# A change to a kernel

A Trainium2 kernel in raw Bass. Each change is traced through the code before it is run; then its result is given, and at the end why.

## The inputs

From the reference program:

~~~python
D_MODEL = 1024
BATCH = 1
SEQ = 256
DEPTH = 1
HEAD_DIM = 64
DA_HEADS = 4
DA_QK = DA_HEADS * 2 * HEAD_DIM
DA_V = DA_HEADS * 2 * HEAD_DIM
NA_HEADS = 8
NA_W = NA_HEADS * HEAD_DIM
GRID_W = 64
NA_ROWS = 8
NA_COLS = 16
Q_BLOCK = 128
D_FF = int(math.ceil(8 * D_MODEL / 3 / 256) * 256)
IN_COLS = 2 * DA_QK + DA_V + 3 * NA_W + 2 * D_MODEL
EPS = 1e-6
NEG = -1e30
MLA_HEADS = 8
MLA_NOPE_DIM = 64
MLA_ROPE_DIM = 32
MLA_QK_DIM = MLA_NOPE_DIM + MLA_ROPE_DIM
MLA_V_DIM = 64
MLA_WIDTH = MLA_HEADS * MLA_V_DIM
MLA_Q_RANK = 384
MLA_KV_RANK = 256
ROPE_THETA = 10000.0
GLA_HEADS = 4
GLA_DV = D_MODEL // 2
GLA_DK = GLA_DV // 2
GLA_HEAD_K = GLA_DK // GLA_HEADS
GLA_HEAD_V = GLA_DV // GLA_HEADS
GLA_GATE_RANK = 16
GLA_GATE_TAU = 16.0
GLA_CHUNK = 64
D_FF_2 = -(-8 * D_MODEL // (3 * 256)) * 256
NORM_EPS = 1e-6
IN_SIZES = (MLA_Q_RANK, MLA_KV_RANK, MLA_ROPE_DIM,
            GLA_DK, GLA_DK, GLA_DV, GLA_GATE_RANK, GLA_DV,
            D_MODEL, D_MODEL)
def setup_inputs(seed=0):
    out = dict(first_inputs(seed))
    for name, value in second_inputs(seed + 1).items():
        if name != "x":
            out[name + "_2"] = value
    return out
def setup_inputs(seed=0):
    import zlib
    import numpy as np
    out = dict(_drawn_inputs(seed))
    spreads = {}
    factors = {'subln_w': 3.056,
     'rpb': 2.714,
     'post_mix_w': 2.982,
     'pre_ffn_w': 3.124,
     'post_ffn_w': 4.538,
     'ln_mix_2': 6.456,
     'mla_norm_cq_2': 8.0,
     'mla_norm_ckv_2': 8.0,
     'gla_b_gate_2': 6.942,
     'gla_norm_2': 8.0,
     'ln_ffn_2': 16.566,
     'final_norm_2': 8.075}
    for name, (base, spread) in spreads.items():
        noise = np.random.default_rng([zlib.crc32(name.encode()), seed]).standard_normal(out[name].shape)
        drawn = base * np.exp(spread * noise) if base else spread * noise
        out[name] = __import__('jax').numpy.asarray(drawn.astype(out[name].dtype))
    for name, factor in factors.items():
        out[name] = (out[name] * factor).astype(out[name].dtype)
    return out
~~~

## The kernel

This version passes the check below. Parts that the changes do not touch are left out, as marked.

~~~python
import math
from contextlib import ExitStack
import concourse.bass as bass
from concourse import mybir
F32 = mybir.dt.float32
F32R = mybir.dt.float32r
I32 = mybir.dt.int32
U32 = mybir.dt.uint32
ALU = mybir.AluOpType
ACT = mybir.ActivationFunctionType
AX = mybir.AxisListType
P = 128
SEQ = 256
TOKS = SEQ // P
D = 1024
KD = D // P
D_FF = 2816
KF = D_FF // P
EPS = 1e-6
FAR = 1e30
BIG = 3e38
DA_HEADS, NA_HEADS, HD = 4, 8, 64
GRID, NA_ROWS, NA_COLS = 64, 8, 16
RPB_ROW, RPB_HEAD = 2 * NA_COLS - 1, (2 * NA_ROWS - 1) * (2 * NA_COLS - 1)
MLA_H, NOPE, ROPE, MLA_QK, MLA_V = 8, 64, 32, 96, 64
Q_RANK, KV_RANK = 384, 256
GLA_H, GLA_DK, GLA_DV, GLA_CHUNK = 4, 64, 128, 64
LEVELS = (32, 16, 8, 4, 2, 1)
RING = 9
LAG = 3
SUPER = [
    ("qk_a", ("w_in",), KD, ((0, 0, 512, 0), (0, 512, 512, 512))),
    ("v_a_q_b", ("w_in",), KD, ((0, 1024, 512, 0), (0, 1536, 512, 512))),
    ("k_b_v_b", ("w_in",), KD, ((0, 2048, 512, 0), (0, 2560, 512, 512))),
    ("gate_a", ("w_in",), KD, ((0, 3072, 512, 0), (0, 3584, 512, 512))),
# ... lines 36 to 57 left out
SC = {s[0]: s for s in SUPER}
FIRST, UNITS = {}, []
# ... lines 60 to 62 left out
def timeline(last=None):
    out = []
    def do(*step):
        return ("do",) + step
    def mm(name, group, tasks=(), lead=0, every=1):
        n = SC[name][2]
        items = [("mm", name, t, kt) for g in range(0, n, group) for t in range(TOKS)
                 for kt in range(g, min(g + group, n))]
        left = list(tasks)
        for i, it in enumerate(items):
            out.append(it)
            if it[3] == n - 1:
                out.append(("take", name, it[2]))
            if left and i >= lead and (i - lead) % every == 0:
                out.extend(left.pop(0))
        for rest in left:
            out.extend(rest)
    def whole(name, t, inside=None, behind=6):
        for kt in range(SC[name][2]):
            out.append(("mm", name, t, kt))
            if inside and kt == behind:
                out.append(inside)
        out.append(("take", name, t))
    def ffn(up, down, tag, nxt):
        whole(f"{up}0", 0, do("norm_turn", tag, 1), 6)
        whole(f"{up}0", 1, do("ffn_turn", f"{up}0", 0), 4)
        for j in range(1, 5):
            name = f"{up}{j}"
            mm(name, 4, [[do("ffn_turn", f"{up}{j - 1}", 1)], [do("ffn_turn", name, 0)]], 4, 11)
        whole(f"{up}5", 0, do("ffn_turn", f"{up}4", 1), 4)
        whole(f"{up}5", 1, do("ffn_turn", f"{up}5", 0), 6)
        tail = KF - KD
        for g in range(0, tail, 4):
            for t in range(TOKS):
                for kt in range(g, min(g + 4, tail)):
                    out.append(("mm", down, t, kt))
                    if (t, kt) == (0, 3):
                        out.append(do("ffn_turn", f"{up}5", 1))
        for t in range(TOKS):
            for kt in range(tail, KF):
                out.append(("mm", down, t, kt))
                if nxt and (t, kt) == (1, KF - 2):
                    out.append(do("norm_turn", nxt, 0))
            if nxt and t == 1:
                out.append(("ahead", FIRST[down] + KF + 5))
            out.append(("take", down, t))
    out.append(do("first_norm", 0))
    out.append(("ahead", 1))
    out.append(do("norm_turn", "mix", 0))
    out.append(do("first_norm", 1))
    whole("qk_a", 0, do("norm_turn", "mix", 1), 3)
    whole("qk_a", 1, do("setup"), 1)
    mm("v_a_q_b", 2, [[do("qk_a_turn", 0)], [do("qk_a_turn", 1)]], 1, 4)
    q = [[] for _ in range(24)]
    q[0].append(do("q_b_turn", 0))
    q[1].append(do("q_b_turn", 1))
    q[9].append(do("k_b_turn", 0))
    q[10].append(do("k_b_turn", 1))
    for i in range(8):
        q[i].append(do("score", "da", i))
        q[i + 1].append(do("combine", i))
        q[i + 2].append(do("turn_p", "da", i))
        q[i + 3].append(do("pv", "da", i))
        if i % 4 == 3:
            q[i + 4].append(do("da_norm", i // 4))
            q[i + 5].append(do("da_heads", i // 4))
            q[i + 6].append(do("turn_y", "da", i // 4))
    for i in range(8):
        q[10 + i].append(do("score", "na", i))
        q[12 + i].append(do("turn_p", "na", i))
        q[13 + i].append(do("pv", "na", i))
        if i % 4 == 3:
            q[14 + i].append(do("head_norm", "na", i // 4))
            q[15 + i].append(do("turn_y", "na", i // 4))
    FIRST_OF = ("da_norm", "head_norm", "score", "pv", "turn_p", "combine", "da_heads", "turn_y")
    order = lambda slot: sorted(slot, key=lambda st: FIRST_OF.index(st[1]) if st[1] in FIRST_OF else -1)
    q = [order(slot) for slot in q]
    mm("k_b_v_b", 1, q[0:8], 1, 2)
    mm("gate_a", 1, q[8:16], 1, 2)
    mm("gate_b", 1, q[16:24], 1, 2)
    mm("branch_a", 4)
    whole("branch_b", 0)
    whole("branch_b", 1, do("norm_turn", "merged", 0), 2)
    whole("out", 0, do("norm_turn", "merged", 1), 3)
    whole("out", 1, do("norm_turn", "ffn", 0), 6)
    ffn("up", "down", "ffn", None if last == 1 else "mix2")
    if last == 1:
        return out
    whole("latent", 0, do("norm_turn", "mix2", 1), 6)
    whole("latent", 1)
    mm("gla_qkv", 4, [[do("latent_turn", 0)], [do("latent_turn", 1)]], 4, 4)
    mm("gla_og", 4, [[do("gla_qk_turn", 0)], [do("gla_qk_turn", 1)]], 4, 4)
    g = [[] for _ in range(13)]
    g[0] = [do("gate_lr_turn", 0)]
# ... lines 157 to 165 left out
    g[12].append(do("gla_state"))
    mm("gate_a2", 1, g[0:8], 1, 2)
    mm("uq", 1, g[8:11], 1, 2)
    mm("ukv", 1, g[11:13], 1, 2)
    m = [[] for _ in range(16)]
    m[0] = [do("gla_output", 0), do("gla_output", 1)]
# ... lines 172 to 181 left out
    m = m[0:3] + [order(slot) for slot in m[3:]]
    mm("gate_b2", 1, m[0:8], 1, 2)
    mm("gla_o", 1, m[8:16], 0, 1)
    whole("mla_o", 0)
    whole("mla_o", 1, do("norm_turn", "merged2", 0), 2)
    whole("out2", 0, do("norm_turn", "merged2", 1), 3)
    whole("out2", 1, do("norm_turn", "ffn2", 0), 6)
    ffn("up2", "down2", "ffn2", None)
    return out
def program(nc, known, last, ins, out):
# ... lines 192 to 194 left out
    with ctx:
        def tick(name, key=None, by=1):
            if name not in sems:
                sems[name] = ctx.enter_context(nc.semaphore(name))
            counts[name] = counts.get(name, 0) + by
            marks[name, key] = counts[name]
            return sems[name], by
        def at(name, key=None):
            if name not in sems:
                sems[name] = ctx.enter_context(nc.semaphore(name))
            return sems[name], known.get((name, key), 1) if known else 1
        def last_of(name):
            return sems[name], counts[name]
        def sb(name, shape, dtype=F32, scope=ctx):
            return scope.enter_context(nc.sbuf_tensor(name, shape, dtype))
        hi = sb("weights_high", [P, RING, 1024], F32R)
        with ExitStack() as s:
            raw = sb("weights_raw", [P, RING, 1024], F32, s)
        lo = sb("weights_low", [P, RING, 1024], F32R)
        row = sb("row", [P, TOKS, D])
        hT = [sb("h_high", [P, KD, SEQ], F32R), sb("h_low", [P, KD, SEQ], F32R)]
        yT = [sb("y_high", [P, KD, SEQ], F32R), sb("y_low", [P, KD, SEQ], F32R)]
        gain = sb("gain", [P, 2, D])
        ident = sb("ident", [P, P])
        stats = sb("stats", [P, 256])
        half = sb("minus_half", [P, 4])
        lam = sb("lambda", [P, 4])
        pos_i = sb("positions", [P, TOKS], I32)
        pos_f = sb("positions_f", [P, TOKS])
        inv = sb("inverse_period", [P, 16])
# ... lines 225 to 230 left out
        after = sb("sum_after", [P, P])
        lmask = sb("level_mask", [P, 7, GLA_CHUNK])
        def sb1(name, shape, dtype=F32):
            return sb(name, shape, dtype, att1)
        with ExitStack() as att1:
# ... lines 236 to 244 left out
            gates1 = sb1("gates_1", [P, 2, TOKS, D])
            lam_in = sb1("lambda_in", [P, 4, HD])
            sub_w = sb1("subln_bc", [P, P])
            dist = sb1("distance", [P, TOKS, SEQ])
            nbias = sb1("minus_bias", [P, NA_HEADS, 6, GRID])
        x = sb("x", [P, TOKS, D])
        with ExitStack() as s:
# ... lines 252 to 259 left out
            ED = sb("level_decay", [P, 512], F32, s)
            QE = sb("level_q", [P, 2, SEQ], F32, s)
            gz, KE = QE, gl
            AC = sb("gla_attn_parts", [P, 2, 4, GLA_CHUNK], F32, s)
            AT = sb("gla_attn_T", [P, TOKS, 2, 2, 2, GLA_CHUNK], F32, s)
            dchunk = sb("chunk_decay", [P, 2, 4], F32, s)
            ST = sb("gla_states", [P, 3, 2, GLA_DV], F32, s)
# ... lines 267 to 291 left out
        acc = ctx.enter_context(nc.psum_tensor("acc", [P, 4, 512], F32))
        aux = [ctx.enter_context(nc.psum_tensor(f"aux{i}", [P, 512], F32)) for i in range(4)]
        def acc_of(t):
            return acc[:, 2 * t:2 * t + 2, :]
        free_col = [0]
        cols = {}
        def stat(key, n=1):
            if key not in cols:
                cols[key] = free_col[0]
                free_col[0] += n
                assert free_col[0] <= 256
            return stats[:, cols[key]:cols[key] + n]
        def operand(name, kt):
            if name in ("branch_a", "mla_o"):
                return yT, kt
            if name in ("branch_b", "gla_o"):
                return yT, 4 + kt
            if name == "uq":
                return yT, kt
            if name == "ukv":
                return yT, 3 + kt
            if name in ("down", "down2"):
                return (yT, kt) if kt < KD else (fT, kt - KD)
            return hT, kt
        OPERAND_READY = {"qk_a": "mix", "branch_a": "y_da", "branch_b": "y_na", "out": "merged", "up0": "ffn",
# ... lines 317 to 319 left out
        for st in steps:
            used_before.append(n_used)
            if st[0] == "mm" and st[2] == TOKS - 1:
                n_used += 1
        n_units = n_used
        def ahead_of(i):
            _, name, _, kt = steps[i]
            return max(used_before[i] + RING - LAG, FIRST[name] + kt + 2)
        names = [s_[0] for s_ in SUPER if FIRST[s_[0]] < n_units]
        def slot_free(u):
            name, kt = UNITS[u]
            return ("mm_done", (name, TOKS - 1)) if kt == SC[name][2] - 1 else ("weights_used", u)
        def unit_width(name):
            return sum(p_[2] for p_ in SC[name][3])
        def att_q(kind, hb, i):
            qt, n = divmod(i, 4)
            s_ = slice(qt * P, qt * P + P)
            if kind == "mla":
                return qmT[:, 2 * n + hb, s_]
            return (qaT if kind == "da" else qbT)[:, hb, n, s_]
        def att_k(kind, hb, i):
            qt, n = divmod(i, 4)
            if kind == "mla":
                return kmT[:, 2 * n + hb, 0:(qt + 1) * P]
            return (kaT if kind == "da" else kbT)[:, n, :]
        def att_keys(kind, i):
            return (i // 4 + 1) * P if kind == "mla" else SEQ
        probs = {"da": T1, "na": T1, "mla": T2}
        probs_T = {"da": PT1, "na": PT1, "mla": PT2}
        block = ctx.enter_context(nc.Block())
        @block.sync
        def _(sp):
            dram = ins
            def load_x(t):
                sp.dma_start(x[:, t, :], dram["x"][0, t * P:(t + 1) * P, :]).then_inc(*tick(f"x_loaded{t}", None, 16))
            def bc(ap, n=P):
                return ap.to_broadcast([n, ap.shape[-1]]) if ap.shape[0] == 1 else ap
            def load_small(dst, src, key):
                sp.dma_start(dst, src).then_inc(*tick("small_loaded", key, 16))
            def weights(u):
                name, kt = UNITS[u]
                slot = u % RING
                if u >= RING:
                    sp.wait_ge(*at(*slot_free(u - RING)))
                for m, c, w, d in SC[name][3]:
                    src = dram[SC[name][1][m]][0, kt * P:(kt + 1) * P, c:c + w]
                    sp.dma_start(raw[:, slot, d:d + w], src).then_inc(*tick(f"raw_loaded{slot}", u, 16))
            load_x(0)
            sp.dma_start(gain[:, 0, :], bc(dram["pre_mix_w"])).then_inc(*tick("gain0", "mix", 16))
            weights(0)
            load_x(1)
            for u in range(1, RING):
                weights(u)
            sp.dma_start(gain[:, 1, :], bc(dram["post_mix_w"])).then_inc(*tick("gain1", "out", 16))
            for n, name in enumerate(("lambda_q1", "lambda_k1", "lambda_q2", "lambda_k2")):
                load_small(lam_in[:, n, :], bc(dram[name]), name)
            load_small(sub_w[:, :], bc(dram["subln_w"]), "subln_w")
            for t in range(TOKS):
                load_small(pos_i[:, t:t + 1], dram["positions_2"][:, t * P:(t + 1) * P].rearrange("a p -> p a"),
                           "positions")
            flat = gates1.rearrange("p g t d -> p (g t d)")
            for r in range(2):
                for h in range(NA_HEADS):
                    src = bass.AP(tensor=dram["rpb"].tensor,
                                  offset=h * RPB_HEAD + (5 - r) * RPB_ROW + NA_COLS - 1 - (GRID - 1),
                                  ap=[[1, GRID], [RPB_ROW, 6], [1, GRID]])
                    dst = flat[r * GRID:(r + 1) * GRID, h * 6 * GRID:(h + 1) * 6 * GRID]
                    sp.dma_start(dst.rearrange("p (t j) -> p t j", t=6), src)\
                        .then_inc(*tick("bias_loaded", (r, h), 16))
            for u in range(RING, n_units):
                weights(u)
                if u == FIRST["gate_b"] + 4:
                    sp.wait_ge(*at("scored", ("da", 7)))
                    for t in range(TOKS):
                        sp.dma_start(x[:, t, :], dram["x"][0, t * P:(t + 1) * P, :])\
                            .then_inc(*tick("x_again", None, 16))
                if u == FIRST["up0"] + 4 and last != 1:
                    sp.wait_ge(*at("merged", ("merged", 1)))
                    for key, dst, src in (("cq", cq_w, bc(dram["mla_norm_cq_2"])),
                                          ("ckv", ckv_w, bc(dram["mla_norm_ckv_2"])),
                                          ("gln", gln_w, bc(dram["gla_norm_2"])),
                                          ("gb", gb_w, bc(dram["gla_b_gate_2"])),
                                          ("gate2", wg2, dram["gla_w_gate2_2"][0])):
                        sp.dma_start(dst[:, :], src).then_inc(*tick("small2_loaded", None, 16))
                if u == 20:
                    sp.wait_ge(*at("pool", "bias_masked"))
                    for g in range(2):
                        for t in range(TOKS):
                            sp.dma_start(gates1[:, g, t, :], bc(dram["b_gate"][:, g * D:(g + 1) * D]))\
                                .then_inc(*tick("gate_bias", None, 16))
            for t in range(TOKS):
                if last == 1:
                    sp.wait_ge(*at("residual", ("down", t)))
                    src = x[:, t, :]
                else:
                    sp.wait_ge(*at("normed", ("final", t)))
                    src = row[:, t, :]
                sp.dma_start(out[0, t * P:(t + 1) * P, :], src).then_inc(*tick("stored", t, 16))
            sp.wait_ge(*at("stored", TOKS - 1))
        @block.scalar
        def _(act):
            split = [0]
            def advance(n):
                while split[0] < min(n, n_units):
                    u = split[0]
                    w = unit_width(UNITS[u][0])
                    act.wait_ge(*at(f"raw_loaded{u % RING}", u))
                    nc.scalar.activation(hi[:, u % RING, 0:w], raw[:, u % RING, 0:w], ACT.Copy)\
                        .then_inc(*tick("high_ready", u))
                    split[0] += 1
            def turned_high(key, bank, n, dst, kt0, t, scale=1.0):
                act.wait_ge(*at("turned", key))
                nc.scalar.activation(dst[0][:, kt0:kt0 + n, t * P:(t + 1) * P],
                                     aux[bank][:, 0:n * P].rearrange("p (k s) -> p k s", k=n), ACT.Copy,
                                     scale=scale).then_inc(*tick("turned_high", key))
            def sum_squares(src, junk, key):
                nc.scalar.activation(junk, src, ACT.Square, accum_out=stat(("ss", key))).then_inc(
                    *tick("sumsq", key))
            def pre_norm(tag, t):
                sum_squares(x[:, t, :], row[:, t, :], (tag, t))
            def take(name, t):
                a0, a1 = acc[:, 2 * t, :], acc[:, 2 * t + 1, :]
                if name not in ("branch_a", "branch_b", "gla_o", "mla_o", "out2", "down2"):
                    act.wait_ge(*at("mm_done", (name, t)))
                if name == "qk_a":
                    nc.scalar.activation(row[:, t, :].rearrange("p (b c) -> p b c", b=2), acc_of(t), ACT.Copy)\
                        .then_inc(*tick("acc_act", (name, t)))
                elif name in ("v_a_q_b", "k_b_v_b"):
                    act.wait_ge(*at("turned", ("qk_a", t, 1) if name == "v_a_q_b" else ("q_b", t)))
                    nc.scalar.activation(row[:, t, 0:512], a1 if name == "v_a_q_b" else a0, ACT.Copy)\
                        .then_inc(*tick("acc_act", (name, t)))
                elif name in ("gate_a", "gate_b"):
# ... lines 452 to 491 left out
            def step(kind, *a):
                if kind == "first_norm":
                    act.wait_ge(*at(f"x_loaded{a[0]}"))
                    pre_norm("mix", a[0])
                elif kind == "setup":
                    act.wait_ge(*at("vec", "sin_args"))
                    nc.scalar.activation(sin[:, :, :], sin[:, :, :], ACT.Sin)
# ... lines 499 to 503 left out
                elif kind == "norm_turn":
# ... lines 505 to 508 left out
                    if t == TOKS - 1:
                        for n, table in enumerate((GAIN0, GAIN1)):
                            if tag in table:
                                key, src = table[tag]
                                src = ins[src]
                                src = src if len(src.shape) == 2 else src.rearrange("(a n) -> a n", a=1)
                                act.dma_start(gain[:, n, :], src.to_broadcast([P, D]))\
                                    .then_inc(*tick(f"gain{n}", key, 16))
                elif kind == "qk_a_turn":
                    t, = a
                    act.wait_ge(*at("turned", ("qk_a", t, 1)))
                    nc.scalar.activation(kaT[:, :, t * P:(t + 1) * P],
                                         aux[2 * t + 1][:, :].rearrange("p (k s) -> p k s", k=4), ACT.Copy)\
                        .then_inc(*tick("turned_out", ("k_a", t)))
                elif kind == "q_b_turn":
                    t, = a
                    act.wait_ge(*at("turned", ("q_b", t)))
                    for hb in range(2):
                        s = slice(hb * HD, hb * HD + HD)
                        i = nc.scalar.activation(qbT[s, hb, :, t * P:(t + 1) * P],
                                                 aux[2][s, :].rearrange("p (k s) -> p k s", k=4),
                                                 ACT.Copy, scale=-HD ** -0.5)
                    i.then_inc(*tick("turned_out", ("q_b", t)))
                elif kind == "k_b_turn":
# ... lines 533 to 537 left out
                elif kind == "score":
                    kind, i = a
                    n = att_keys(kind, i)
                    T = probs[kind]
                    act.wait_ge(*at("logits", (kind, i)))
                    for hb in range(2):
                        j = nc.scalar.activation(T[:, i % 2, hb * 256:hb * 256 + n], T[:, i % 2, hb * 256:hb * 256 + n],
                                                 ACT.Exp, scale=-1.0, bias=stat(("min", kind, i), 2)[:, hb:hb + 1],
                                                 accum_out=stat(("sum", kind, i // 4), 8)[
                                                     :, 2 * (i % 4) + hb:2 * (i % 4) + hb + 1])
                        j.then_inc(*tick("probs", (kind, i)))
# ... lines 549 to 640 left out
        def _(pe):
            reader = {}
            acc_reader = {}
            def operand_key(tag, t):
                if tag.startswith("y_"):
                    return ("y", tag[2:], t)
                return (tag, t, 1)
            def into(bank):
                if bank in reader:
                    pe.wait_ge(*at(*reader[bank]))
            def turn(key, bank, tiles, read):
                into(bank)
                for n, src in enumerate(tiles):
                    w = src.shape[-1]
                    i = nc.tensor.transpose(aux[bank][0:w, n * P:(n + 1) * P], src, ident[:, :])
                i.then_inc(*tick("turned", key))
                reader[bank] = read
            def slices(ap, n):
                return [ap[:, k * P:(k + 1) * P] for k in range(n)]
            ACC_READ = {"qk_a": ("acc_act",), "v_a_q_b": ("acc_act", "acc_vec"), "k_b_v_b": ("acc_act", "acc_vec"),
# ... lines 661 to 690 left out
            def step(kind, *a):
                if kind == "norm_turn":
                    tag, t = a
                    src = ("merged", (tag, t)) if tag.startswith("merged") else ("normed", (tag, t))
                    pe.wait_ge(*at(*src))
                    for b in range(2):
                        turn((tag, t, b), 2 * t + b, slices(row[:, t, 512 * b:512 * b + 512], 4),
                             ("turned_low", (tag, t, b)))
                elif kind == "qk_a_turn":
                    t, = a
                    pe.wait_ge(*at("acc_act", ("qk_a", t)))
                    for b, r in ((0, ("vec", ("q_a", t))), (1, ("turned_out", ("k_a", t)))):
                        turn(("qk_a", t, b), 2 * t + b, slices(row[:, t, 512 * b:512 * b + 512], 4), r)
                elif kind in ("q_b_turn", "k_b_turn"):
                    t, = a
                    pe.wait_ge(*at("acc_act", ("v_a_q_b" if kind == "q_b_turn" else "k_b_v_b", t)))
                    turn((kind[:3], t), 2, slices(row[:, t, 0:512], 4), ("turned_out", (kind[:3], t)))
                elif kind == "score":
# ... lines 709 to 725 left out
                elif kind == "turn_p":
                    kind, i = a
                    T = probs[kind]
# ... lines 729 to 878 left out
        def _(dve):
            split = [0]
            def advance(n):
                while split[0] < min(n, n_units):
                    u = split[0]
                    w = unit_width(UNITS[u][0])
                    dve.wait_ge(*at("high_ready", u))
                    nc.vector.tensor_tensor(lo[:, u % RING, 0:w], raw[:, u % RING, 0:w],
                                            hi[:, u % RING, 0:w].bitcast(F32), ALU.subtract)\
                        .then_inc(*tick("low_ready", u))
                    split[0] += 1
            def then(i):
                i.then_inc(*tick("vec_chain"))
                dve.wait_ge(*last_of("vec_chain"))
            def signal(i, name, key, wait=False):
                i.then_inc(*tick(name, key))
                if wait:
                    dve.wait_ge(*last_of(name))
            def turned_low(key, bank, n, dst, kt0, t, scale=1.0):
                dve.wait_ge(*at("turned_high", key))
                s = slice(t * P, (t + 1) * P)
                nc.vector.scalar_tensor_tensor(dst[1][:, kt0:kt0 + n, s],
                                               aux[bank][:, 0:n * P].rearrange("p (k s) -> p k s", k=n), scale,
                                               dst[0][:, kt0:kt0 + n, s].bitcast(F32), ALU.mult, ALU.subtract)\
                    .then_inc(*tick("turned_low", key))
            def normed(tag, t, g):
                dve.wait_ge(*at("rstd", (tag, t)))
                dve.wait_ge(*at(f"gain{g}", tag))
                nc.vector.scalar_tensor_tensor(row[:, t, :], x[:, t, :], stat(("rstd", (tag, t))), gain[:, g, :],
                                               ALU.mult, ALU.mult).then_inc(*tick("normed", (tag, t)))
            def bcast(ap, n):
                return ap.rearrange("p (k o) -> p k o", o=1).to_broadcast([P, ap.shape[1], n])
            def take(name, t):
# ... lines 912 to 939 left out
                elif name in ("out", "down"):
                    dve.wait_ge(*at("rstd", ("post_" + name, t)))
                    dve.wait_ge(*at("gain1", name))
                    signal(nc.vector.scalar_tensor_tensor(two(row[:, t, :]), acc_of(t),
                                                          stat(("rstd", ("post_" + name, t))), two(gain[:, 1, :]),
# ... lines 945 to 981 left out
                elif name == "uq":
# ... lines 983 to 987 left out
                    A = rt[:, 0, :, :, :].rearrange("p h a d -> p h (a d)")
                    B = rt[:, 1, :, :, :].rearrange("p h a d -> p h (a d)")
# ... lines 990 to 1006 left out
            def step(kind, *a):
# ... lines 1008 to 1016 left out
                elif kind == "qk_a_turn":
                    t, = a
                    dve.wait_ge(*at("turned", ("qk_a", t, 0)))
                    for c in range(2):
                        s = slice(c * HD, c * HD + HD)
                        i = nc.vector.tensor_tensor(
                            qaT[s, c, :, t * P:(t + 1) * P], aux[2 * t][s, :].rearrange("p (k s) -> p k s", k=4),
                            stat("q_scale", 4)[s, :].rearrange("p (k o) -> p k o", o=1).to_broadcast([HD, 4, P]),
                            ALU.mult)
                    signal(i, "vec", ("q_a", t))
                elif kind == "score":
                    kind, i = a
                    qt, n = divmod(i, 4)
                    T = probs[kind]
# ... lines 1031 to 1040 left out
                    for hb in range(2):
# ... lines 1042 to 1048 left out
                        nc.vector.tensor_tensor_reduce(
                            out=T[:, i % 2, hb * 256:hb * 256 + keys], in0=aux[i % 2][:, hb * 256:hb * 256 + keys],
                            in1=add, scale=scale, scalar=BIG, op0=ALU.add, op1=ALU.min,
                            accum_out=stat(("min", kind, i), 2)[:, hb:hb + 1]).then_inc(*tick("logits", (kind, i)))
                elif kind == "combine":
                    i, = a
                    T = T1[:, i % 2, :]
                    dve.wait_ge(*at("probs", ("da", i)))
                    if i == 0:
                        dve.wait_ge(*at("vec", "lambda"))
                    r = stat(("rsum", i), 2)
                    c = 2 * (i % 4)
                    then(nc.vector.reciprocal(r, stat(("sum", "da", i // 4), 8)[:, c:c + 2]))
                    then(nc.vector.tensor_scalar(r[:, 1:2], r[:, 1:2], lam[:, 2:3], None, ALU.mult))
                    then(nc.vector.tensor_scalar(T[:, 256:512], T[:, 256:512], r[:, 1:2], None, ALU.mult))
                    signal(nc.vector.scalar_tensor_tensor(T[:, 0:256], T[:, 0:256], r[:, 0:1], T[:, 256:512],
                                                          ALU.mult, ALU.subtract), "vec", ("combined", i))
                elif kind == "da_norm":
                    qt, = a
                    dve.wait_ge(*at("act", ("da_sq", qt)))
                    signal(nc.vector.tensor_reduce(stat(("ss", ("da", qt)), 4),
                                                   ob1.rearrange("p (h d) -> p h d", h=4), AX.X, ALU.add),
                           "sumsq_vec", ("da", qt))
                elif kind == "da_heads":
# ... lines 1073 to 1075 left out
                    signal(nc.vector.tensor_tensor(o, row[:, qt, 512:1024].rearrange("p (h d) -> p h d", h=4),
                                                   bcast(stat(("rstd", ("da", qt)), 4), P), ALU.mult),
                           "vec", ("heads", "da", qt), True)
                    signal(nc.vector.tensor_tensor(o, o, sub_w.rearrange("p (o d) -> p o d", o=1)
                                                   .to_broadcast([P, 4, P]), ALU.mult), "vec", ("y", "da", qt))
                elif kind == "head_norm":
                    kind, qt = a
                    dve.wait_ge(*at("pv_done", (kind, 4 * qt + 3)))
                    if kind == "na":
                        dve.wait_ge(*at("turned", ("y", "da", 1) if qt == 0 else ("y", "na", 0)))
                    r = stat(("sum", kind, qt), 8)
                    then(nc.vector.reciprocal(r, r))
                    o = ob1[:, :] if kind == "na" else ob2[:, qt, :]
                    i = nc.vector.tensor_tensor(o.rearrange("p (h d) -> p h d", h=8),
                                                aux[3].rearrange("p (h d) -> p h d", h=8), bcast(r, HD), ALU.mult)
                    i.then_inc(*tick("vec", ("heads", kind, qt)))
                    marks["vec", ("y", kind, qt)] = counts["vec"]
# ... lines 1093 to 1142 left out
                        dve.wait_ge(*at("pool", "level_masks"))
                    else:
                        dve.wait_ge(*at("vec", ("level", n - 1)))
                    for hb in range(2):
                        i = nc.vector.copy_predicated(
                            AC[:, hb, :, :],
                            lmask[:, n, :].bitcast(U32).rearrange("p (o j) -> p o j", o=1)
                            .to_broadcast([P, 4, GLA_CHUNK]),
                            aux[2 * (n % 2) + hb][:, 0:256].rearrange("p (k i) -> p k i", k=4))
                        i.then_inc(*tick("vec", ("level", n)))
                elif kind == "gla_state":
                    dve.wait_ge(*at("gla_done", "state"))
                    dve.wait_ge(*at("act", "dchunk"))
                    then(nc.vector.tensor_copy(ST[:, 0, :, :].rearrange("p f e -> p (f e)"), aux[2][:, 0:256]))
                    for c, b, col in ((1, 3, 0), (2, 2, 256)):
                        for f in range(2):
                            i = nc.vector.scalar_tensor_tensor(
                                ST[:, c, f, :], ST[:, c - 1, f, :], dchunk[:, f, c:c + 1],
                                aux[b][:, col + f * P:col + f * P + P], ALU.mult, ALU.add)
                            signal(i, "vec", "states", c == 1)
                elif kind == "gla_output":
                    t, = a
                    dve.wait_ge(*at("act", ("gla_sq", t)))
                    o = ob2[:, t, :].rearrange("p (h d) -> p h d", h=4)
                    signal(nc.vector.tensor_reduce(stat(("ss", ("gla", t)), 4), o, AX.X, ALU.add),
                           "sumsq_vec", ("gla", t))
                    dve.wait_ge(*at("rstd", ("gla", t)))
                    signal(nc.vector.tensor_tensor(o, aux[t].rearrange("p (h d) -> p h d", h=4),
                                                   bcast(stat(("rstd", ("gla", t)), 4), P), ALU.mult),
                           "vec", ("gla_heads", t))
            def setup():
                for i in range(16):
                    m = nc.vector.memset(inv[:, i:i + 1], 1.0 / (10000.0 ** (i / 16)))
                for n in range(4):
                    m = nc.vector.memset(stat("q_scale", 4)[:, n:n + 1], -HD ** -0.5 * 4.0 ** (n + 1))
                then(m)
                dve.wait_ge(*at("small_loaded", "positions"))
                then(nc.vector.tensor_copy(pos_f[:, :], pos_i[:, :]))
                for t in range(TOKS):
                    m = nc.vector.tensor_scalar(angle[:, t, :], inv[:, :], pos_f[:, t:t + 1], None, ALU.mult)
                then(m)
                magic = 1.5 * 2.0 ** 23
                then(nc.vector.tensor_scalar(turns[:, :, :], angle[:, :, :], 1 / (2 * math.pi), magic, ALU.mult, ALU.add))
                then(nc.vector.tensor_scalar(turns[:, :, :], turns[:, :, :], -magic, None, ALU.add))
                c1, c2 = 6.28125, 0.0019350051879882812
                c3 = 2 * math.pi - c1 - c2
                then(nc.vector.scalar_tensor_tensor(sin[:, :, :], turns[:, :, :], -c1, angle[:, :, :], ALU.mult, ALU.add))
                then(nc.vector.scalar_tensor_tensor(sin[:, :, :], turns[:, :, :], -c2, sin[:, :, :], ALU.mult, ALU.add))
                then(nc.vector.scalar_tensor_tensor(sin[:, :, :], turns[:, :, :], -c3, sin[:, :, :], ALU.mult, ALU.add))
                then(nc.vector.tensor_scalar(sin[:, :, :], sin[:, :, :], math.pi - 1e-6, -math.pi + 1e-6,
                                             ALU.min, ALU.max))
                then(nc.vector.scalar_tensor_tensor(angle[:, :, :], sin[:, :, :], -1.0, sin[:, :, :], ALU.mult, ALU.max))
                signal(nc.vector.tensor_scalar(angle[:, :, :], angle[:, :, :], -1.0, math.pi / 2, ALU.mult, ALU.add),
                       "vec", "sin_args")
                for n in range(2):
                    m = nc.vector.tensor_tensor_reduce(out=lam_in[:, 2 * n, :], in0=lam_in[:, 2 * n, :],
                                                       in1=lam_in[:, 2 * n + 1, :], scale=1.0, scalar=0.0, op0=ALU.mult,
                                                       op1=ALU.add, accum_out=lam[:, n:n + 1])
                    signal(m, "vec", "lambda_dots")
                nc.vector.tensor_scalar(sub_w[:, :], sub_w[:, :], 0.8, None, ALU.mult)
                dve.wait_ge(*at("pool", "iota"))
                nc.vector.scalar_tensor_tensor(dist[:, :, :], dist[:, :, :], -1.0, dist[:, :, :], ALU.mult, ALU.max)
                dve.wait_ge(*at("act", "lambda_exp"))
                then(nc.vector.tensor_tensor(lam[:, 2:3], lam[:, 0:1], lam[:, 1:2], ALU.subtract))
                signal(nc.vector.tensor_scalar(lam[:, 2:3], lam[:, 2:3], 0.8 - 0.6, None, ALU.add), "vec", "lambda", True)
            for i, st in enumerate(steps):
                if st[0] == "mm":
                    advance(ahead_of(i))
                elif st[0] == "take":
                    take(*st[1:])
                elif st[0] == "ahead":
                    advance(st[1])
                else:
                    step(*st[1:])
        @block.gpsimd
        def _(pool):
            g = nc.gpsimd
            def then(i):
                i.then_inc(*tick("pool_chain"))
                pool.wait_ge(*last_of("pool_chain"))
            def done(i, name, key):
                i.then_inc(*tick(name, key))
                pool.wait_ge(*last_of(name))
            def rstd(sem, key, n, width=1):
                pool.wait_ge(*at(sem, key))
                ms = stat(("ms", key), width)
                then(g.tensor_scalar(ms, stat(("ss", key), width), 1.0 / n, EPS, ALU.mult, ALU.add))
                done(g.tensor_tensor(stat(("rstd", key), width), ms, half[:, 0:width], ALU.pow), "rstd", key)
            def take(name, t):
                if name in ("out", "down"):
                    rstd("sumsq", ("post_" + name, t), D)
                elif name == "latent":
                    rstd("sumsq", ("cq", t), Q_RANK)
                    rstd("sumsq", ("ckv", t), KV_RANK)
                elif name == "gla_og":
                    pool.wait_ge(*at("acc_vec", (name, t)))
                    pool.wait_ge(*at("vec", "gln"))
                    s = sil[:, t, :].rearrange("p (h d) -> p h d", h=4)
                    done(g.tensor_tensor(s, s, gln_w.rearrange("p (o d) -> p o d", o=1).to_broadcast([P, 4, GLA_DV]),
# ... lines 1242 to 1286 left out
            for T in (qaT, qbT):
                for n in range(2):
                    done(g.memset(T[64 - 64 * n:128 - 64 * n, n, :, :], 0.0), "pool", "q_zero")
            pool.wait_ge(*at("bias_loaded", (1, NA_HEADS - 1)))
            flat = gates1.rearrange("p g t d -> p (g t d)")[:, 0:NA_HEADS * 6 * GRID]
            nb = nbias.rearrange("p h t j -> p (h t) j")
            then(g.tensor_scalar(nb, flat.rearrange("p (k j) -> p k j", j=GRID)[:, :, ::-1], -1.0, 0.0,
                                 ALU.mult, ALU.add))
            edge = NA_COLS // 2
            for r in range(2):
                s = slice(r * GRID, (r + 1) * GRID)
                part = nb[s, :, 0:GRID - NA_COLS]
                then(g.affine_select(out=part, in_=part, compare_op=ALU.is_ge, fill=FAR, base=edge,
                                     pattern=[[0, NA_HEADS * 6], [1, GRID - NA_COLS]], channel_multiplier=-1))
                part = nb[s, :, NA_COLS:GRID]
                done(g.affine_select(out=part, in_=part, compare_op=ALU.is_ge, fill=FAR, base=edge - 1 - NA_COLS,
                                     pattern=[[0, NA_HEADS * 6], [-1, GRID - NA_COLS]], channel_multiplier=1),
                     "pool", "bias_masked")
            then(g.memset(causal[:, :], 0.0))
# ... lines 1306 to 1316 left out
            for r in range(2):
                s = slice(64 * r, 64 * r + 64)
                then(g.affine_select(out=lmask[s, 0, :], in_=lmask[s, 0, :], compare_op=ALU.not_equal, fill=1.0,
                                     base=0, pattern=[[-1, 64]], channel_multiplier=1))
            for n, m in enumerate(LEVELS):
                part = lmask[:, n + 1, :].rearrange("p (b s) -> p b s", s=2 * m)[:, :, m:2 * m]
                then(g.memset(part, 1.0))
# ... lines 1324 to 1329 left out
            done(g.memset(half[:, :], -0.5), "pool", "level_masks")
            for i, st in enumerate(steps):
                if st == ("do", "gla_qk_turn", 0):
                    pool.wait_ge(*at("mm_done", ("latent", 1)))
# ... lines 1334 to 1337 left out
                if st[0] == "take":
                    take(*st[1:])
                elif st[0] in ("mm", "ahead"):
                    continue
                else:
                    step(*st[1:])
    return marks
_INS = ['x', 'pre_mix_w', 'w_in', 'b_gate', 'lambda_q1', 'lambda_k1', 'lambda_q2', 'lambda_k2', 'subln_w', 'rpb',
        'w_branch_a', 'w_branch_b', 'w_out', 'post_mix_w', 'pre_ffn_w', 'w_gate', 'w_up', 'w_down', 'post_ffn_w',
        'positions_2', 'ln_mix_2', 'w_in_2', 'mla_norm_cq_2', 'mla_w_uq_2', 'mla_norm_ckv_2', 'mla_w_ukv_2',
        'mla_w_o_2', 'gla_w_gate2_2', 'gla_b_gate_2', 'gla_norm_2', 'gla_w_o_2', 'w_out_2', 'ln_ffn_2',
        'ffn_w_gate_2', 'ffn_w_up_2', 'ffn_w_down_2', 'final_norm_2']
LAST = 2
def kernel(**inputs):
# ... lines 1352 to 1356 left out
    for _ in range(2):
        nc = _bacc.Bacc("TRN2", target_bir_lowering=False, num_devices=1)
        arrays, args = {}, {}
        for name in _INS:
            a = inputs[name]
            if name == 'rpb':
                a = a[..., ::-1]
            a = _np.ascontiguousarray(a)
            arrays[f"in_{name}_dram"] = a
            args[name] = nc.dram_tensor(f"in_{name}_dram", a.shape, _mybir.dt.from_np(a.dtype),
                                        kind="ExternalInput").ap()
        out = nc.dram_tensor("out_0_dram", (1, SEQ, D), _mybir.dt.float32, kind="ExternalOutput").ap()
# ... lines 1369 to 1372 left out
~~~

## The check

Each version is built for the chip and then run in the instruction-level simulator with its race detector on. The run must end, and the outputs must be finite and agree with the reference within bounds. A version can fail by a data race, a semaphore race, a deadlock, NaN or inf, wrong values, a read of memory that it has not written, or a refusal by the build. The simulator fills memory that was never written with NaN and refuses most reads of bytes that still belong to an earlier tile. The race detector takes semaphore waits and drains, with what follows from them, as order. Queue order serves between TensorE's matmuls and transposes, except in the row-tile case below; on another engine it does not order a compute instruction's write after an earlier compute instruction's read, whatever the distance. It also counts as data races, when nothing orders them, two engines on one PSUM bank and 32-partition quadrant, reads included; two matmuls from different row tiles of one tiling mode into one bank and quadrant; and two Pool instructions in which different Q7 cores both read or both write the same 16 partitions, the cores being counted from each operand's start partition. A wait on an engine's compute instruction covers its earlier compute instructions. Most reads of SBUF or PSUM bytes last written under another tensor's name are refused, padding included.

## Change 1, to the kernel above

~~~diff
--- before.py
+++ after.py
@@ -111,8 +111,8 @@
     out.append(do("norm_turn", "mix", 0))
     out.append(do("first_norm", 1))
     whole("qk_a", 0, do("norm_turn", "mix", 1), 3)
-    whole("qk_a", 1, do("setup"), 1)
-    mm("v_a_q_b", 2, [[do("qk_a_turn", 0)], [do("qk_a_turn", 1)]], 1, 4)
+    whole("qk_a", 1)
+    mm("v_a_q_b", 2, [[do("qk_a_turn", 0)], [do("qk_a_turn", 1)], [do("setup")]], 1, 4)
     q = [[] for _ in range(24)]
     q[0].append(do("q_b_turn", 0))
     q[1].append(do("q_b_turn", 1))
@@ -370,24 +370,27 @@
             load_x(1)
             for u in range(1, RING):
                 weights(u)
-            sp.dma_start(gain[:, 1, :], bc(dram["post_mix_w"])).then_inc(*tick("gain1", "out", 16))
-            for n, name in enumerate(("lambda_q1", "lambda_k1", "lambda_q2", "lambda_k2")):
-                load_small(lam_in[:, n, :], bc(dram[name]), name)
-            load_small(sub_w[:, :], bc(dram["subln_w"]), "subln_w")
-            for t in range(TOKS):
-                load_small(pos_i[:, t:t + 1], dram["positions_2"][:, t * P:(t + 1) * P].rearrange("a p -> p a"),
-                           "positions")
             flat = gates1.rearrange("p g t d -> p (g t d)")
-            for r in range(2):
-                for h in range(NA_HEADS):
-                    src = bass.AP(tensor=dram["rpb"].tensor,
-                                  offset=h * RPB_HEAD + (5 - r) * RPB_ROW + NA_COLS - 1 - (GRID - 1),
-                                  ap=[[1, GRID], [RPB_ROW, 6], [1, GRID]])
-                    dst = flat[r * GRID:(r + 1) * GRID, h * 6 * GRID:(h + 1) * 6 * GRID]
-                    sp.dma_start(dst.rearrange("p (t j) -> p t j", t=6), src)\
-                        .then_inc(*tick("bias_loaded", (r, h), 16))
+            def load_bias(r, h):
+                src = bass.AP(tensor=dram["rpb"].tensor,
+                              offset=h * RPB_HEAD + (5 - r) * RPB_ROW + NA_COLS - 1 - (GRID - 1),
+                              ap=[[1, GRID], [RPB_ROW, 6], [1, GRID]])
+                dst = flat[r * GRID:(r + 1) * GRID, h * 6 * GRID:(h + 1) * 6 * GRID]
+                sp.dma_start(dst.rearrange("p (t j) -> p t j", t=6), src)\
+                    .then_inc(*tick("bias_loaded", (r, h), 16))
             for u in range(RING, n_units):
                 weights(u)
+                if u == RING + 1:
+                    for n, name in enumerate(("lambda_q1", "lambda_k1", "lambda_q2", "lambda_k2")):
+                        load_small(lam_in[:, n, :], bc(dram[name]), name)
+                    load_small(sub_w[:, :], bc(dram["subln_w"]), "subln_w")
+                if u == RING + 2:
+                    for t in range(TOKS):
+                        load_small(pos_i[:, t:t + 1], dram["positions_2"][:, t * P:(t + 1) * P]
+                                   .rearrange("a p -> p a"), "positions")
+                if RING + 3 <= u < RING + 3 + NA_HEADS:
+                    for r in range(2):
+                        load_bias(r, u - RING - 3)
                 if u == FIRST["gate_b"] + 4:
                     sp.wait_ge(*at("scored", ("da", 7)))
                     for t in range(TOKS):
@@ -401,12 +404,13 @@
                                           ("gb", gb_w, bc(dram["gla_b_gate_2"])),
                                           ("gate2", wg2, dram["gla_w_gate2_2"][0])):
                         sp.dma_start(dst[:, :], src).then_inc(*tick("small2_loaded", None, 16))
-                if u == 20:
+                if u == 30:
                     sp.wait_ge(*at("pool", "bias_masked"))
                     for g in range(2):
                         for t in range(TOKS):
                             sp.dma_start(gates1[:, g, t, :], bc(dram["b_gate"][:, g * D:(g + 1) * D]))\
                                 .then_inc(*tick("gate_bias", None, 16))
+                    sp.dma_start(gain[:, 1, :], bc(dram["post_mix_w"])).then_inc(*tick("gain1", "out", 16))
             for t in range(TOKS):
                 if last == 1:
                     sp.wait_ge(*at("residual", ("down", t)))
~~~

### Trace

1. The hunks.
 - Timeline: `do("setup")` leaves `whole("qk_a", 1, ...)` and becomes the third task of `mm("v_a_q_b", 2, ..., 1, 4)`.
 - SP preamble: the loads of `gain[:, 1, :]`, `lam_in`, `sub_w`, `pos_i` and the rpb bias leave the place before the ring loop. `load_bias(r, h)` replaces the loop body.
 - SP ring loop: the lambda and subln loads go after `weights(10)`, the positions after `weights(11)`, and the bias pair for head h after `weights(12 + h)`.
 - SP gate bias: `u == 20` becomes `u == 30`, and the `gain1` load keyed "out" follows it.

2. Where setup now falls. `SC["v_a_q_b"][2]` is 8, the group is 2, lead 1, every 4. Items 0 to 3 are (t0,k0), (t0,k1), (t1,k0), (t1,k1). Items 4 to 7 repeat this for k2, k3, and item 8 is (t0,k4). Tasks are popped at i = 1, 5 and 9, so `qk_a_turn 0` follows item 1, `qk_a_turn 1` follows item 5 and `setup` follows item 9. Before the change, setup stood behind kt 1 of qk_a's second half, ahead of both turns.

3. What does setup write that the two turns read? The Vector `setup()` has `m = nc.vector.memset(stat("q_scale", 4)[:, n:n + 1], -HD ** -0.5 * 4.0 ** (n + 1))` for n = 0 to 3, closed by `then(m)`. The Vector `qk_a_turn` has `stat("q_scale", 4)[s, :].rearrange(...).to_broadcast([HD, 4, P])` as second input of a `tensor_tensor`. Its only printed wait is `dve.wait_ge(*at("turned", ("qk_a", t, 0)))`, and that semaphore comes from PE transposes that do not touch `stats`.

4. Could another writer fill those four columns first? `stat` gives each key its own columns and never reuses them. The printed code has exactly one writer of the key "q_scale", inside `def setup():`. The call of `setup()` is among the left-out lines of the Vector `step`. The printed main loop calls only `advance`, `take` and `step`, so the call most plausibly belongs to the step kind "setup". In that case the first trip of `qk_a_turn`, c = 0 with t = 0, multiplies the bank 0 transposes by four columns of `stats` that nothing has written. Both turns come before the memset, on one in-order engine, so this happens on every schedule that reaches the turn.

5. Is there also an ordering fault? The memset now follows a read of the same columns in the same queue. `signal(i, "vec", ("q_a", t))` has no wait. Between item 5 and item 9 only `advance` waits on `high_ready` are printed, for units loaded well ahead. A path back through `low_ready`, PE, SP and ACT needs a slot reuse nine units later. Nothing printed orders this write after the read, so a write-after-read race is a second candidate, met later than the read.

6. Other setup products. `lam[:, 2:3]` is first read in `combine` 0, which waits on `("vec", "lambda")` and falls in `k_b_v_b`, after setup. `sub_w` and `dist` are also used from `k_b_v_b` or later. `inv` and `sin` serve the second layer. These moves stay behind their writer.

7. Can the loads deadlock setup? `weights(9)` waits for unit 0 and `weights(11)` for `weights_used` of unit 2, both from the second half of qk_a. The positions therefore issue before setup is reached, and the lambda loads issue after `weights(10)`. ACT's setup waits on `("vec", "sin_args")`, which needs only the `small_loaded` loads (lambda, `subln_w` and positions) and earlier Vector work. This suspicion closes for setup itself.

8. Can Pool stall on the bias? Pool holds `pool.wait_ge(*at("bias_loaded", (1, NA_HEADS - 1)))` before its loop over steps. That load now follows `weights(19)`, which waits for unit 10, a v_a_q_b unit. If the rstd of "mix" were computed only in that loop, qk_a could never start and SP would stop at `weights(9)`: a deadlock. The lines holding the Pool `step`, its early preamble and the Vector `first_norm` are left out. `half` gets its -0.5 in a printed memset after the bias wait, which hints at this danger. A separate `first_norm` step hints at another path. This place stays open.

9. The bias count. Heads 0 to 7 load at u = 12 to 19, with r 0 then r 1, so (1, 7) is still the last increment, and all 16 heads' halves are issued. Full completion of the sixteen DMAs gives 256, and Pool's wait is for that total. `gates1` is overwritten at u = 30 only after `("pool", "bias_masked")`. `bias_masked` needs no unit past 19, so that wait is satisfiable provided step 8 is.

10. The gate bias and gain. gate_a covers units 24 to 31. SP issues unit 30 once unit 21 is used, then issues the bias rows, and unit 31 follows; the gate_a take comes after unit 31. The `gain1` load keyed "out" is its first load, and it is used in take "out", far later. ACT's later `gain1` loads come from the GAIN1 table at norm turns, so the first load remains early in time. No fault is seen here.

11. Weighing. The surest printed fault is the read of `q_scale` in `qk_a_turn` before its only memset: the simulator holds never-written bytes there. The same bytes would appear as NaN if that were reported first. The write-after-read race of step 5 comes later in time. The deadlock of step 8 would come earlier, but it rests on unprinted lines. The forecast is a failure by reading memory that was never written.

Verdict before the run: it reads memory that it has not written, or goes out of bounds (chance of passing: 3 in 100).

### Result

The version read memory that it had not written, or went out of bounds.

~~~text
RuntimeError: Attempt to read data for sbuf tensor stats (id: 16) accessed memory that's uninitialized
~~~

## Trying a fix

Steps 3 and 4 found it: the uninitialized read of `stats` (id: 16) fits the four "q_scale" columns in the Vector `qk_a_turn`. A repair must fill them before task one while `setup` stays third; a waited memset before the Vector step loop also removes step 5's late write.

~~~diff
--- before.py
+++ after.py
@@ -1178,6 +1178,4 @@
                 for i in range(16):
                     m = nc.vector.memset(inv[:, i:i + 1], 1.0 / (10000.0 ** (i / 16)))
-                for n in range(4):
-                    m = nc.vector.memset(stat("q_scale", 4)[:, n:n + 1], -HD ** -0.5 * 4.0 ** (n + 1))
                 then(m)
                 dve.wait_ge(*at("small_loaded", "positions"))
@@ -1210,4 +1208,7 @@
                 then(nc.vector.tensor_tensor(lam[:, 2:3], lam[:, 0:1], lam[:, 1:2], ALU.subtract))
                 signal(nc.vector.tensor_scalar(lam[:, 2:3], lam[:, 2:3], 0.8 - 0.6, None, ALU.add), "vec", "lambda", True)
+            for n in range(4):
+                m = nc.vector.memset(stat("q_scale", 4)[:, n:n + 1], -HD ** -0.5 * 4.0 ** (n + 1))
+            then(m)
             for i, st in enumerate(steps):
                 if st[0] == "mm":
~~~

The four memsets and their wait now precede every Vector step, so both turns read finished columns and nothing rewrites them. `stats` gains no column, and `then(m)` in `setup` still covers `inv`. The wait needs no other engine. What remains is a fault hidden behind the first: Pool's late bias wait from step 8, or left-out code that relied on the early `setup`. The bias needs unit 10, used before `setup`, so a pass is likelier. Chance of passing: 84 in 100.

The patched version passed the check.

The pass confirms the cause and that the late bias loads neither deadlock nor race in the simulator; the patched version was not run on a chip. The patch cures the fault: both turns now follow finished writes. It gives up only the late place of the four small memsets and adds one wait on Vector's own work before its steps. The rest of `setup` stays late. The two hunks were tested only together.

## Why change 1 failed

A constant must be written before its first reader, and a reader's wait protects only what that wait covers. The rule comes from the code and the check: in this version `("turned", ("qk_a", t, 0))` does not cover the "q_scale" memset. Before the change, the place of `do("setup")` in the timeline, ahead of both turns, protected these lines.

A chip would be harmed too, by the code: the Q values would be scaled by whatever those bytes held, and the right scales would be written afterwards. No chip run is shown.

The trace in hindsight. The forecast was right, by the right cause. Steps 2 to 4 decided it: items 1, 5 and 9 recount correctly, and the only printed writer of "q_scale" is in `setup()`. Step 4 rested on the left-out call of `setup()`; the results support that guess. Step 8 left a deadlock open: the patched version keeps the late bias loads and Pool's wait on them, so it does not occur in the simulator. The write-after-read doubt of step 5 was not reported in the failing version, and the patched version does not have it, since the memsets now precede both reads.

To carry over. When a setup step is moved later in an interleaved timeline, list every constant it writes, small scale columns in a shared tensor included, and check that the first reader of each still comes after it, behind a wait that covers the write. A reader that waits only for its other operand does not protect the constant, unless that wait also covers the constant's write.
